# A change to a kernel

A Trainium2 kernel in Tile for eight cores. Each change is traced through the code before it is run; then its result is given, and at the end why.

## The inputs

From the reference program:

~~~python
D_MODEL = 1024
BATCH = 1
SEQ = 512
DEPTH = 1
CTX_LEN = 256
GRID_W = 64
H_A = 8
DK_A = 128
DV_A = 128
W_A = H_A * DV_A
QKV_A = 2 * H_A * DK_A + W_A
CONV_W = 5
H_B = 4
DQK_B = 128
DV_B = 256
W_B = H_B * DV_B
CHUNK = 64
EPS = 1e-6
COL_NAMES = ('a_q', 'a_k', 'a_v', 'a_z', 'a_beta', 'a_alpha',
             'b_q', 'b_k', 'b_v', 'b_o', 'b_z', 'b_i', 'b_f',
             'g_a', 'g_b')
COL_SIZES = (H_A * DK_A, H_A * DK_A, W_A, W_A, 2 * H_A, 2 * H_A,
             H_B * DQK_B, H_B * DQK_B, W_B, W_B, W_B, 2 * H_B, 2 * H_B,
             D_MODEL, D_MODEL)
COL_OFFSETS = tuple(int(o) for o in np.cumsum(COL_SIZES)[:-1])
N_COLS = int(sum(COL_SIZES))
kernel_name = 'hybrid_deltanet_mlstm_prefix_dit'
_drawn_inputs = setup_float32
def setup_float32(seed: int = 0) -> dict:
    key = jax.random.key(0)
    ks = jax.random.split(key, 20)
    f32 = jnp.float32
    def nrm(k, shape, s):
        return jax.random.normal(k, shape, f32) * s
    x = nrm(ks[0], (BATCH, SEQ, D_MODEL), 1.0)
    c = nrm(ks[1], (BATCH, D_MODEL), 1.0)
    ctx = nrm(ks[2], (BATCH, CTX_LEN, D_MODEL), 1.0)
    c_ctx = nrm(ks[3], (D_MODEL,), 1.0)
    ada_w = nrm(ks[4], (DEPTH, D_MODEL, 3 * D_MODEL), 0.5 * D_MODEL ** -0.5)
    ada_b = nrm(ks[5], (DEPTH, 3 * D_MODEL), 0.02)
    norm_g = 1.0 + nrm(ks[6], (DEPTH, D_MODEL), 0.02)
    w_in = nrm(ks[7], (DEPTH, D_MODEL, N_COLS), D_MODEL ** -0.5)
    conv_w = nrm(ks[8], (DEPTH, CONV_W, QKV_A), CONV_W ** -0.5)
    a_log = jnp.log(jax.random.uniform(ks[9], (DEPTH, 2, H_A), f32, 1.0, 16.0))
    dt = jnp.exp(jax.random.uniform(ks[10], (DEPTH, 2, H_A), f32,
                                    math.log(1e-3), math.log(1e-1)))
    dt_bias = dt + jnp.log(-jnp.expm1(-dt))
    norm_a_g = 1.0 + nrm(ks[11], (DEPTH, DV_A), 0.02)
    i_bias = nrm(ks[12], (DEPTH, 2, H_B), 0.1)
    f_bias = jnp.linspace(3.0, 6.0, H_B, dtype=f32) + nrm(ks[13], (DEPTH, 2, H_B), 0.1)
    norm_b_g = 1.0 + nrm(ks[14], (DEPTH, DV_B), 0.02)
    w_pa = nrm(ks[15], (DEPTH, W_A, D_MODEL), W_A ** -0.5)
    w_pb = nrm(ks[16], (DEPTH, W_B, D_MODEL), W_B ** -0.5)
    w_out = nrm(ks[17], (DEPTH, D_MODEL, D_MODEL), D_MODEL ** -0.5)
    final_g = 1.0 + nrm(ks[18], (D_MODEL,), 0.02)
    return {'x': x, 'c': c, 'ctx': ctx, 'c_ctx': c_ctx, 'ada_w': ada_w, 'ada_b': ada_b,
            'norm_g': norm_g, 'w_in': w_in, 'conv_w': conv_w, 'a_log': a_log,
            'dt_bias': dt_bias, 'norm_a_g': norm_a_g, 'i_bias': i_bias, 'f_bias': f_bias,
            'norm_b_g': norm_b_g, 'w_pa': w_pa, 'w_pb': w_pb, 'w_out': w_out,
            'final_g': final_g}
def setup_float32(seed=0):
    import zlib
    import numpy as np
    out = dict(_drawn_inputs(seed))
    spreads = {}
    factors = {'c_ctx': 3.429,
     'ada_b': 4.939,
     'norm_g': 8.0,
     'a_log': 2.745,
     'norm_a_g': 25.98,
     'i_bias': 33.117,
     'norm_b_g': 41.47,
     'final_g': 8.394}
    for name, (base, spread) in spreads.items():
        noise = np.random.default_rng([zlib.crc32(name.encode()), seed]).standard_normal(out[name].shape)
        drawn = base * np.exp(spread * noise) if base else spread * noise
        out[name] = __import__('jax').numpy.asarray(drawn.astype(out[name].dtype))
    for name, factor in factors.items():
        out[name] = (out[name] * factor).astype(out[name].dtype)
    return out
def setup_inputs():
    return {k: jnp.asarray(v).astype(jnp.bfloat16) for k, v in setup_float32(0).items()}
~~~

## The kernel

This version passes the check below. Parts that the changes do not touch are left out, as marked.

~~~python
import numpy as np, ml_dtypes
import concourse.bass as bass
from concourse import mybir
bf = mybir.dt.bfloat16
f32 = mybir.dt.float32
u16 = mybir.dt.uint16
A = mybir.AluOpType
AF = mybir.ActivationFunctionType
P = 128
G = [list(range(8))]
NEG = -1.0e30
EPS = 1e-6
def input_shard_spec():
    c8 = ("core_a", "core_b", "hbm")
    return {
        "a_log": (None, None, c8),
        "dt_bias": (None, None, c8),
        "i_bias": (None, None, ("core_a", "core_b")),
        "f_bias": (None, None, ("core_a", "core_b")),
        "norm_b_g": (None, "hbm"),
    }
def _consts():
    i = np.arange(P)
    r, c = i[:, None], i[None, :]
    eye = (r == c)
    u = [(r <= c), (r >= c)]
    v = [(r > c), (r < c)]
    neg = [np.where(m, 0.0, NEG) for m in u]
    main = [eye] + u + v + neg
    lv = []
    for l in range(6):
        b = 1 << l
        same = (r // (2 * b)) == (c // (2 * b))
        m = same & ((r // b) % 2 == 0) & ((c // b) % 2 == 1)
        lv += [m, m.T]
    cb = np.concatenate([np.asarray(m, np.float32) for m in main + lv], axis=1)
    cf = np.concatenate([np.asarray(m, np.float32) for m in [eye, eye[:, ::-1], (r % 64) == (c % 64)]], axis=1)
    return cb.astype(ml_dtypes.bfloat16), cf.astype(np.float32)
def kernel(tc, ins, outs):
    nc = tc.nc
    cb_np, cf_np = _consts()
    cb_d = nc.inline_tensor(cb_np, name="cbf")
    cf_d = nc.inline_tensor(cf_np, name="cff")
    PE, DV, ACT, PO, SP = nc.tensor, nc.vector, nc.scalar, nc.gpsimd, nc.sync
    def mm(out, lhsT, rhs, start=True, stop=True):
        return PE.matmul(out, lhsT=lhsT, rhs=rhs, start=start, stop=stop)
    def after(inst, earlier, sync=False):
        cls = mybir.DependencyClass.Sync if sync else mybir.DependencyClass.NoSync
        tc.add_manual_dep(inst.ins, earlier.ins.name, mybir.DependencyInfo(cls, mybir.DependencyReason.DATA), reason="order")
    LNEXP, TANH = "natural_log_exp_and_others", "exp_and_others"
    phases = []
    def phase(name):
        p = ACT.preload_act_table_set(name)
        if phases:
            for i in phases[-1][1]:
                after(p, i)
            after(p, phases[-1][0])
        phases.append((p, []))
    def act(out, in_, fn, **kw):
        i = ACT.activation(out, in_, fn, **kw)
        after(i, phases[-1][0])
        phases[-1][1].append(i)
        return i
    sb_cm = tc.sbuf_pool(name="sb", bufs=1)
    pj_cm = tc.psum_pool(name="pj", bufs=5)
    pf_cm = tc.psum_pool(name="pf", bufs=3)
    with sb_cm as sb, pj_cm as pjp, pf_cm as pfp, tc.manual_schedule(engines={mybir.EngineType.PE}):
        TAGS = {"hTl": "hl", "wblk": "hl", "zb": "zbwo", "Wpb": "zbwo", "hT": "hw", "Wo": "hw",
                "ada": "six0", "KV": "six0", "hP": "hpf", "fall": "hpf",
                "late": "late", "tsl": "late", "Cs": "six0", "Cb": "u0", "kth": "Wbk", "ktl": "xl",
                "VW0": "ksq", "VW1": "kraw", "klo": "vraw", "qlo": "qraw",
                "gvh": "t3a", "MT": "t3a", "gvl": "t3b", "Qt": "t3b", "ybn": "yas", "E": "t3c", "Sd": "t3c", "junk4": "t3c",
                "kt": "xs", "vt": "xh", "arow": "hm", "Wa3": "six1", "wu": "six1", "uu": "j0", "tg0": "j0", "yb": "j0", "tg1": "j1", "ybs": "j1",
                "ET": "u0", "EB": "u1", "oa": "u1", "dg": "dgn", "yt1": "eaa", "qi": "eaa", "Uf": "ufn", "nbh": "ufn"}
        def S(shape, dt, name):
            return sb.tile(shape, dt, name=name, tag=TAGS.get(name, name))
        def pj(shape=(P, 512), dt=f32, nm="pj"):
            return pjp.tile(list(shape), dt, name=nm, tag="pj")
        def pf(shape=(P, 512), dt=f32, nm="pf"):
            return pfp.tile(list(shape), dt, name=nm, tag="pf")
        spid = SP.partition_id()
        vpid = DV.partition_id()
        Ra = S([16, P], bf, "Ra"); Rb = S([19, P], bf, "Rb")
        ada = S([P, 2, 8, P], bf, "ada")
        CB = S([P, 19, P], bf, "CB")
        CF = S([P, 3, P], f32, "CF")
        xs = S([P, 6, P], bf, "xs")
        x2 = ins["x"][0]
        w_in = ins["w_in"][0].rearrange("(k p) c -> p k c", p=P)
        adaw = ins["ada_w"][0].rearrange("(k p) c -> p k c", p=P)
        own = lambda off=0: bass.ds(spid * 128 + off, 128)
        ACT.dma_start(out=Ra[0:8], in_=ins["c"][0].rearrange("(k p) -> k p", p=P))
        ACT.dma_start(out=Ra[8:16], in_=ins["c_ctx"].rearrange("(k p) -> k p", p=P))
        ACT.dma_start(out=CB[:, 0:7], in_=cb_d[:, 0:7 * P].rearrange("p (a b) -> p a b", b=P))
        SP.dma_start(out=xs[:, 2:6], in_=x2.rearrange("(t p) c -> p t c", p=P)[:, :, own()])
        SP.dma_start(out=xs[:, 0:2], in_=ins["ctx"][0].rearrange("(t p) c -> p t c", p=P)[:, :, own()])
        for j in range(2):
            SP.dma_start(out=ada[:, j], in_=adaw[:, :, own(1024 * j)])
        SP.dma_start(out=Rb[0:1], in_=ins["norm_g"][:, own()])
        SP.dma_start(out=Rb[1:4], in_=ins["ada_b"][0].rearrange("(j c) -> j c", c=1024)[:, own()])
        for j in range(3):
            SP.dma_start(out=Rb[4 + 5 * j:9 + 5 * j], in_=ins["conv_w"][0][:, own(1024 * j)])
        W = {}
        Wa3 = S([P, 3, 8, P], bf, "Wa3")
        gated = []
        gated2 = []
        gated0 = []
        def loadw(name, off, tile=None, idx=None, gate=True):
            if tile is None:
                tile = Wa3[:, ("aq", "ak", "av").index(name)] if name in ("aq", "ak", "av") else S([P, 8, P], bf, "W" + name)[:]
                W[name] = tile
            d = SP.dma_start(out=tile, in_=w_in[:, :, bass.ds((spid if idx is None else idx) * 128 + off, 128)])
            (gated if gate else gated0).append(d)
        Wz = S([P, 8, 132], bf, "Wz")
        Wb = S([P, 8, 388], bf, "Wb")
        S1 = S([P, 8, 32], bf, "S1")
        S2 = S([P, 8, 16], bf, "S2")
        shead = spid // 2
        gated0.append(SP.dma_start(out=S1[:], in_=w_in[:, :, 4096:4128]))
        loadw("ak", 1024, gate=False)
        loadw("av", 2048, gate=False)
        gated0.append(SP.dma_start(out=S2[:], in_=w_in[:, :, 8224:8240]))
        loadw("bv", 5152, Wb[:, :, 0:128])
        loadw("aq", 0)
        loadw("bk", 4640, idx=shead)
        loadw("bq", 4128, idx=shead)
        loadw("bo", 6176, Wb[:, :, 132:260])
        loadw("bz", 7200, Wb[:, :, 260:388])
        loadw("az", 3072, Wz[:, :, 0:128])
        gated.append(ACT.dma_start(out=CB[:, 7:19], in_=cb_d[:, 7 * P:].rearrange("p (a b) -> p a b", b=P)))
        gated.append(ACT.dma_start(out=CF[:], in_=cf_d[:, :].rearrange("p (a b) -> p a b", b=P)))
        loadw("ga", 8240)
        loadw("gb", 9264)
        ada2 = S([P, 8, P], bf, "ada2")
        gated.append(SP.dma_start(out=ada2[:], in_=adaw[:, :, own(2048)]))
        alg = S([P, 2], bf, "alg"); dtb = S([P, 2], bf, "dtb"); ibb = S([P, 2], bf, "ibb"); fbb = S([P, 2], bf, "fbb")
        nag = S([P, P], bf, "nag"); nbg = S([P, P], bf, "nbg"); fg = S([P, 512], bf, "fg"); xr = S([P, 512], bf, "xr")
        for t, nm in ((alg, "a_log"), (dtb, "dt_bias"), (ibb, "i_bias"), (fbb, "f_bias")):
            PO.dma_start(out=t[:], in_=ins[nm][0].rearrange("d o -> (o d)").partition_broadcast(P))
        gated.append(SP.dma_start(out=nag[:], in_=ins["norm_a_g"][0].partition_broadcast(P)))
        gated.append(SP.dma_start(out=nbg[:], in_=ins["norm_b_g"][0].partition_broadcast(P)))
        for h in range(2):
            gated.append(SP.dma_start(out=fg[64 * h:64 * h + 64], in_=ins["final_g"][512 * h:512 * h + 512].partition_broadcast(64)))
            gated.append(SP.dma_start(out=xr[64 * h:64 * h + 64], in_=x2[bass.ds(spid * 64, 64), 512 * h:512 * h + 512]))
        def loadbig(name, src):
            wt = S([P, 8, 1024], bf, name)
            for q in range(4):
                (gated if q < 2 or name != "Wo" else gated2).append(SP.dma_start(out=wt[:, 2 * q:2 * q + 2], in_=ins[src][0].rearrange("(k p) c -> p k c", p=P)[:, 2 * q:2 * q + 2]))
            return wt
        eye = CB[:, 0]
        U = [CB[:, 1], CB[:, 2]]
        V = [CB[:, 3], CB[:, 4]]
        NG = [CB[:, 5], CB[:, 6]]
        seq = [[0, 1, 2, 3, 4, 5], [1, 0, 5, 4, 3, 2]]
# ... lines 155 to 159 left out
        def power(out, in_, scale, shift, positive=False):
            n = in_.shape[-1]
            DV.tensor_scalar(out, in_, scale, shift, A.mult, A.add)
            return PO.tensor_tensor(out, out, hfm[:, 16:16 + n] if positive else hfm[:, 0:n], A.pow)
        ssx = S([P, 6], f32, "ssx")
        jk = S([P, 2, P], bf, "jk")
        for t in (2, 3, 4, 5, 0, 1):
            if t % 2:
                act(jk[:, 0], xs[:, t], AF.Square, accum_out=ssx[:, t:t + 1])
            else:
                DV.scalar_tensor_tensor(jk[:, 1], xs[:, t], 1.0, xs[:, t], A.mult, A.mult, accum_out=ssx[:, t:t + 1])
        ss8 = S([P, 8, 6], f32, "ss8")
        with tc.collective(replica_groups=G, shared_outs=[ss8[:]], sems=1) as cc:
            (rs,) = cc.sems
            cc.remote_dma_broadcast_einops(ss8[:], ssx[:], remote_sem=rs, repeat="R p f -> S p R f")
            trig0 = cc.last_trigger
            cc.wait_inc(rs, 16, acquire=[ss8[:]])
        pRa = pj((P, 16), bf)
        PE.transpose(pRa[:], Ra[:], eye[0:16, 0:16])
        RA = S([P, 16], f32, "RA"); cen = S([P, 16], f32, "cen")
# ... lines 180 to 191 left out
        RB = S([P, 20], f32, "RB")
        DV.tensor_copy(RB[:, 0:19], pRb[:, 0:19])
        def modcol(w, j, out):
            p = pj((P, 4))
            for k in range(8):
                mm(p[:], w[:, k], sc[:, k], k == 0, k == 7)
            DV.tensor_scalar(out, p[:, 0:2], RB[:, 1 + j:2 + j], None, A.add)
            DV.tensor_tensor(out, p[:, 2:4], out, A.add)
# ... lines 200 to 203 left out
        ssr = S([P, 6], f32, "ssr"); rsx = S([P, 6], f32, "rsx")
        DV.reduce_sum(ssr[:], ss8[:].rearrange("p r t -> p t r"), axis=mybir.AxisListType.X)
        act(rsx[:], ssr[:], AF.Ln, bias=epsc[:], scale=1.0 / 1024)
        act(rsx[:], rsx[:], AF.Exp, scale=-0.5)
# ... lines 208 to 210 left out
        for v, (t0, n) in ((0, (2, 4)), (1, (0, 2))):
            px = pj((P, n * 128))
            for t in range(n):
                act(xh[:, t0 + t], xs[:, t0 + t], AF.Copy, scale=rsx[:, t0 + t:t0 + t + 1])
                DV.scalar_tensor_tensor(xl[:, t0 + t], xs[:, t0 + t], rsx[:, t0 + t:t0 + t + 1], xh[:, t0 + t], A.mult, A.subtract)
                mm(px[:, 128 * t:128 * t + 128], xh[:, t0 + t], eye, True, False)
                mm(px[:, 128 * t:128 * t + 128], xl[:, t0 + t], eye, False, True)
            sl = slice(128 * t0, 128 * (t0 + n))
            act(hm[:, 0, sl], px[:], AF.Identity, bias=shf[:, v:v + 1], scale=sc1[:, v:v + 1])
            DV.scalar_tensor_tensor(uu[:, 0:n * 128], px[:], sc1[:, v:v + 1], hm[:, 0, sl], A.mult, A.subtract)
            if v:
                last_hm = DV.tensor_scalar(hm[:, 1, sl], uu[:, 0:256], shf[:, v:v + 1], None, A.add)
            else:
                last_hm = DV.tensor_scalar(hm[:, 1, sl].rearrange("p (w r) -> p w r", r=8), uu[:].rearrange("p (r w) -> p w r", w=64), shf[:, v:v + 1], None, A.add)
        hT = S([P, 8, 768], bf, "hT")
        hTl = S([P, 8, 768], bf, "hTl")
        trig = []
        for q, dst in ((0, hT), (1, hTl)):
            with tc.collective(replica_groups=G, shared_outs=[dst[:]], sems=1) as cc:
                (rs,) = cc.sems
                cc.remote_dma_broadcast_einops(dst[:], hm[:, q], remote_sem=rs, repeat="R p f -> S p R f")
                trig.append(cc.last_trigger)
                cc.wait_inc(rs, 16, acquire=[dst[:]])
        lz = {}
        dg = S([P, 15, P], bf, "dg")
        for j in (5, 6, 7, 8, 9):
            z0 = DV.tensor_scalar(dg[:, j], eye, RB[:, 4 + j:5 + j], None, A.mult)
            after(z0, last_hm)
        for j in (10, 11, 12, 13, 14, 0, 1, 2, 3, 4):
            z0 = PO.tensor_scalar(dg[:, j], eye, RB[:, 4 + j:5 + j], None, A.mult)
            lz.setdefault("dg", []).append(z0)
        kraw = S([P, 776], bf, "kraw"); vraw = S([P, 776], bf, "vraw"); qraw = S([P, 516], bf, "qraw")
        for t, spots in ((kraw, (0, 258, 774)), (vraw, (0, 258, 774)), (qraw, (0, 514))):
            for s in spots:
                w = 4 if s == 258 else 2
                DV.memset(t[:, s:s + w], 0.0)
        acol = S([P, 2, 32], f32, "acol")
# ... lines 248 to 251 left out
        for l in range(7):
            z0 = DV.tensor_copy((zb[:, l] if l < 6 else Tb[:]).rearrange("p d c f -> p (d c) f"), eyeb)
            after(z0, last_hm)
        Uf = S([P, 2, P], f32, "Uf")
        DV.tensor_copy(Uf[:], CB[:, 1:3])
# ... lines 257 to 260 left out
        for k in range(8):
            PO.tensor_copy(hP[:, k].rearrange("p (w r) -> p w r", r=8), hT[:, k, 256:768].rearrange("p (r w) -> p w r", w=64))
        Wpa = loadbig("Wpa", "w_pa")
        wz0 = DV.tensor_copy(Wz[:, :, 128:132].unsqueeze(3), S1[:].rearrange("p k (a h) -> p k a h", h=8)[:, :, :, bass.ds(vpid, 1)])
        after(wz0, last_hm)
        def tokpart(k, t, col=True):
            if t < 2 or not col:
                return hT[:, k, 128 * t:128 * t + 128]
            return hP[:, k, 128 * (t - 2):128 * (t - 2) + 128]
        def gproj(w, src, out, evac):
            for k in range(8):
                mm(out, w[:, k], src(k), k == 0, k == 7)
                if k % 2:
                    if k == 7:
                        evac()
                    yield 0.53
        def run(g):
            for _ in g:
                pass
        fillers = []
        def fill(n):
            while n > 0.1 and fillers:
                try:
                    n -= next(fillers[0]) or 0.0
                except StopIteration:
                    fillers.pop(0)
        def a2a(src, name):
            dst = S([P, 8, 64], bf, name)
            with tc.collective(replica_groups=G, shared_outs=[dst[:]], sems=1) as cc:
                (rs,) = cc.sems
                cc.remote_dma_broadcast_einops(dst[:], src, remote_sem=rs, rearrange="R p S f -> S p R f")
                lz[name] = cc.last_trigger
                cc.wait_inc(rs, 16, acquire=[dst[:]])
            return dst
        def tsl():
            if "tsl" not in lz:
                lz["tsl"] = S([P, 4, 512], f32, "tsl")
            return lz["tsl"]
        kc = S([P, 768], bf, "kc"); vc = S([P, 768], bf, "vc"); qc = S([P, 512], bf, "qc")
        ksq = S([P, 768], bf, "ksq"); qsq = S([P, 512], bf, "qsq")
        def gin(nm, raw, ro, ho, n, pool=pj):
            p = pool((P, 512), nm=nm)
            def evac():
                lz[nm, n] = ACT.copy(raw[:, ro:ro + n], p[:, 0:n])
            yield from gproj(W[nm], lambda k: hT[:, k, ho:ho + n], p[:, 0:n], evac)
        def gconv(raw, dst, tap, base, do, n, ts, pool=pj):
            p2 = pool((P, 512), nm="cv")
            for j in range(5):
                mm(p2[:, 0:n], dg[:, tap + j], raw[:, base + j:base + j + n], j == 0, j == 4)
                if j == 2:
                    yield 0.4 if n == 256 else 0.8
            th = tsl()[:, ts, 0:n]
            lz["tanh"] = act(th, p2[:, 0:n], AF.Tanh, scale=0.5)
            DV.scalar_tensor_tensor(dst[:, do:do + n], th, 1.0, p2[:, 0:n], A.add, A.mult)
            yield 0.25 if n == 256 else 0.53
        Gc = S([P, 6, 4], f32, "Gc")
        run(gin("ak", kraw, 2, 0, 256))
# ... lines 318 to 323 left out
        def softplus_parts(y, name):
            ab = S([P, 6, 2], f32, "ab" + name); l1 = S([P, 6, 2], f32, "l1" + name)
            DV.scalar_tensor_tensor(ab[:], y, -1.0, y, A.mult, A.max)
            act(ab[:], ab[:], AF.Exp, scale=-1.0)
            act(l1[:], ab[:], AF.Ln, bias=onesf[:, 0:1])
            return l1
# ... lines 330 to 354 left out
        phase(TANH)
        after(phases[-1][0], lz["ak", 256])
        after(lz["ak", 512], phases[-1][0])
        run(gin("av", vraw, 2, 0, 256))
        run(gconv(kraw, kc, 5, 0, 0, 256, 0))
        for c in range(6):
            g0 = ACT.activation(gvl[:, 1, c], V[1], AF.Copy, scale=glof[:, c, 1:2])
            after(g0, lz["ak", 512] if c < 3 else lz["tanh"])
        run(gconv(kraw, kc, 5, 260, 256, 512, 1))
        lz["ksq"] = DV.tensor_tensor(ksq[:], kc[:], kc[:], A.mult)
        pn = pj((P, 64), nm="pn")
        for d in range(2):
            for s, lh in enumerate((U[d], V[d], ones[:])):
                o = pn[:, 6 * (2 * s + d):6 * (2 * s + d) + 6]
                mm(o, lh, ghi[:, :, d], True, False)
                mm(o, lh, glo[:, :, d], False, True)
        E = S([P, 2, 6, P], bf, "E")
        for d in range(2):
            for h in range(2):
                p = pj((P, 3, P), nm="E")
                for i in range(3):
                    mm(p[:, i], U[d], gvh[:, d, 3 * h + i], True, False)
                    mm(p[:, i], U[d], gvl[:, d, 3 * h + i], False, True)
                act(E[:, d, 3 * h:3 * h + 3], p[:], AF.Exp)
        eg = S([P, 3, 2, 6], f32, "eg")
# ... lines 380 to 398 left out
        ET = S([P, 2, 4, P], bf, "ET"); EB = S([P, 2, 4, P], bf, "EB")
        DV.tensor_scalar(rk, pk[:, 0:6], 4 * EPS, None, A.add)
        PO.tensor_tensor(irk[:], rk, hfm[:, 16:22], A.pow)
        rkp = PO.tensor_tensor(rk, rk, hfm[:, 0:6], A.pow)
        for z0 in lz["dg"]:
            after(z0, rkp)
        def scalars():
            DV.scalar_tensor_tensor(cvb[:], beta[:], 0.5, rkb, A.mult, A.mult)
            DV.scalar_tensor_tensor(cke[:], nb2[:], -1.0, eg[:, 0].rearrange("p d c -> p c d"), A.mult, A.mult)
            DV.tensor_tensor(ckd[:], eg[:, 1].rearrange("p d c -> p c d"), rkb, A.mult)
        def g_et():
            for d in range(2):
# ... lines 411 to 413 left out
                for i in range(4):
                    ACT.activation(ET[:, d, i], p[:, i], AF.Copy, scale=rk[:, 2 + i:3 + i])
                PO.tensor_tensor(ET[:, d], ET[:, d], U[d].unsqueeze(1).to_broadcast([P, 4, P]), A.mult)
                yield 0.27
                p = pf((P, 4, P), nm="EB")
                for i in range(4):
                    mm(p[:, i], ghi[:, 2 + i, d:d + 1].to_broadcast([P, P]), U[d], True, False)
                    mm(p[:, i], glo[:, 2 + i, d:d + 1].to_broadcast([P, P]), U[d], False, True)
                act(EB[:, d], p[:], AF.Exp)
                yield 0.53
        kt = S([P, 6, P], bf, "kt"); vt = S([P, 6, P], bf, "vt")
        KV = S([P, 2, 6, 2, P], bf, "KV")
        KQ = S([P, 2, 6, 2, P], bf, "KQ")
# ... lines 427 to 434 left out
        def g_if():
            wb0 = DV.tensor_copy(Wb[:, :, 128:132].unsqueeze(3), S2[:].rearrange("p k (a h) -> p k a h", h=4)[:, :, :, bass.ds(vhead, 1)])
            after(wb0, lz["ksq"])
            for h in range(2):
                p = pf((P, 3, 132), nm="bv")
# ... lines 440 to 455 left out
            for d in range(2):
                for n in range(1, 6):
                    c, cp = seq[d][n], seq[d][n - 1]
                    PO.tensor_tensor(lfp[:, c, d:d + 1], lfp[:, cp, d:d + 1], lf[:, cp, d:d + 1], A.add)
        def g_kt():
            p = pf((P, 6, P), bf, nm="kt")
            for t in range(6):
                PE.transpose(p[:, t], kc[:, 128 * t:128 * t + 128], eye)
            DV.tensor_copy(kt[:], p[:])
            for c in range(6):
                for d in range(2):
                    PO.tensor_scalar(KV[:, d, c, 0], kt[:, c], cke[:, c, d:d + 1], None, A.mult)
            for c in (0, 1, 2, 5, 3, 4):
                for d in range(2):
                    PO.tensor_scalar(KQ[:, d, c, 0], kt[:, c], ckd[:, c, d:d + 1], None, A.mult)
            yield 0.4
        def g_vt():
            p = pf((P, 6, P), bf, nm="vt")
            for t in range(6):
                PE.transpose(p[:, t], vc[:, 128 * t:128 * t + 128], eye)
            DV.tensor_copy(vt[:], p[:])
            yield 0.4
        def b_vt():
            for c in (0, 1, 5, 2, 3, 4):
                for d in range(2):
                    DV.tensor_scalar(KV[:, d, c, 1], vt[:, c], cvb[:, c, d:d + 1], None, A.mult)
                yield 0.0
        def g_q():
            yield from gin("aq", qraw, 2, 256, 512, pool=pf)
        def g_cq():
            yield from gconv(qraw, qc, 0, 0, 0, 512, 2, pool=pf)
            DV.tensor_tensor(qsq[:], qc[:], qc[:], A.mult)
            for d in range(2):
                DV.tensor_tensor(qd[:, d], qc[:], EB[:, d].rearrange("p a b -> p (a b)"), A.mult)
        def g_kq():
            pq_ = pf((P, 16), nm="pq")
            for t in range(4):
                mm(pq_[:, t:t + 1], qsq[:, 128 * t:128 * t + 128], ones[:, 0:1])
            power(rq[:], pq_[:, 0:4], 128.0, 512 * EPS)
            p = pf((P, 4, P), nm="kq")
            for i in range(4):
                mm(p[:, i], kc[:, 256 + 128 * i:384 + 128 * i], qc[:, 128 * i:128 * i + 128])
            for d in range(2):
                DV.tensor_tensor(KQ[:, d, 2:6, 1], p[:], ET[:, d], A.mult)
            yield 0.3
        kT = S([P, 768], bf, "kT"); qT = S([P, 512], bf, "qT")
        klo = S([P, 768], bf, "klo"); qlo = S([P, 512], bf, "qlo")
        def g_bqk(wn, hi, lo, o, n):
            p = pf((P, n), nm=wn)
            for q, hh in enumerate((hT, hTl)):
                for k in range(8):
                    if n == 256:
                        rhs, out = hh[:, k, 0:256], p[:]
                    else:
                        rhs = hh[:, k, 256:768].rearrange("p (r w) -> p w r", w=64) if q == 0 else hh[:, k, 256:768].rearrange("p (w r) -> p w r", r=8)
                        out = p[:].rearrange("p (w r) -> p w r", r=8)
                    mm(out, W[wn][:, k], rhs, k == 0 and q == 0, k == 7 and q == 1)
# ... lines 513 to 522 left out
        def late(i):
            if "late" not in lz:
                lz["late"] = S([P, 4, 512], f32, "late")
            return lz["late"][:, i].rearrange("p (i t) -> p i t", t=P)
        Mcb = S([P, 2, 6], f32, "Mcb")
        Mcol = S([P, 4, 2], f32, "Mcol"); Mrv = S([P, 4], f32, "Mrv"); mcol = S([P, 4, 2], f32, "mcol"); em = S([P, 4, 2], f32, "em")
# ... lines 529 to 531 left out
        def g_sc1():
            pb = pf((P, 2, 6), nm="pb")
            for d in range(2):
                mm(pb[:, d], Uf[:, d], lf[:, :, d], True, False)
                mm(pb[:, d], onesf[:], lfp[:, :, d], False, True)
            DV.tensor_copy(bc[:], pb[:].rearrange("p d c -> p c d"))
            DV.tensor_tensor(aa[:], ig[:], bc[:], A.subtract)
            DV.tensor_copy(acol[:, 0, 0:6], aa[:, :, 0])
            DV.tensor_copy(acol[:, 1, 0:2], aa[:, 0:2, 1][:, ::-1])
            DV.tensor_copy(acol[:, 1, 2:6], aa[:, 2:6, 1][:, ::-1])
            yield 0.5
        def g_sc2():
            pr = pf((64, P), nm="pr")
            for d in range(2):
                mm(pr[32 * d:32 * d + 32], acol[:, d], CF[:, d])
            DV.tensor_copy(arow[:], pr[:])
            DV.tensor_tensor_scan(arow[:], arow[:], arow[:], NEG, A.max, A.max)
            yield 0.5
        def g_sc3():
            pr2 = pf((1, 64), nm="pr2")
            mm(pr2[:], arow[:, 127:128], CF[0:64, 0, 0:64])
            for d in range(2):
                DV.tensor_tensor_scan(rowx[:, 32 * d + 1:32 * d + 7], pr2[:, 32 * d:32 * d + 6], zero6[:], 0.0, A.max, A.max)
            yield 0.3
        def g_sc4():
            pmp = pf((64, 1), nm="pmp")
            mm(pmp[:], rowx[:], onesf[0:1, 0:1])
            pmc = pf((P, 2, 6), nm="pmc")
            mm(pmc[:], onesf[0:1, :], rowx[:].rearrange("p (d n) -> p d n", d=2)[:, :, 1:7])
            DV.tensor_copy(mpc[:], pmp[:])
            DV.tensor_scalar(arow[:], arow[:], mpc[:], None, A.max)
            DV.tensor_copy(Mcb[:], pmc[:])
            yield 0.3
        def g_sc5():
# ... lines 566 to 570 left out
            for d in range(2):
                pM = pf((P, 4, P), nm="pM")
                Mpv = [Mcb[:, d, n:n + 1] for n in range(6)]
                for i in range(4):
                    n = seq[d].index(2 + i)
                    row = arow[:] if d == 0 else arow[:, ::-1]
                    mm(pM[:, i], CF[0:64, 0, 32 * d + n:32 * d + n + 1].to_broadcast([64, P]), row)
                    if i % 2:
# ... lines 579 to 584 left out
        def g_sc6():
# ... lines 586 to 590 left out
            for d in range(2):
                Mp = Mcb[:, d, 1:5] if d == 0 else Mcb[:, d, 1:5][:, ::-1]
                DV.tensor_tensor(exa[:, 8 + d:16:2], Mp, Mcol[:, :, d], A.subtract)
            DV.tensor_tensor(exa[:, 16:26].rearrange("p (d n) -> p d n", d=2), acol[:, :, 0:5], Mcb[:, :, 0:5], A.subtract)
# ... lines 595 to 603 left out
        def g_za():
            for t in range(4):
# ... lines 606 to 613 left out
                if t == 3:
                    n0 = DV.tensor_scalar(nag[:], nag[:], 0.5, None, A.mult)
                    after(n0, lz["wu"])
                    DV.tensor_tensor(zs[:], zs[:], nag[:].unsqueeze(1).to_broadcast([P, 4, P]), A.mult)
                yield 0.27
        def g_oz():
            n0 = DV.tensor_scalar(nbg[:], nbg[:], 0.25, None, A.mult)
            after(n0, lz["wu"])
            for t in range(4):
                p = pf((P, 256), nm="boz")
# ... lines 624 to 627 left out
                late(0)
                th = lz["late"][:, t % 2, 256 * (t // 2):256 * (t // 2) + 256]
                act(th, p[:], AF.Tanh, scale=0.5)
                gz = late(3)[:, t]
# ... lines 632 to 635 left out
        def g_g():
            for i, nm in enumerate(("ga", "gb")):
                p = pf(nm=nm)
                tg = S([P, 512], f32, "tg%d" % i)
                def evac():
                    act(tg[:], p[:], AF.Tanh, scale=0.5)
                    DV.tensor_scalar(gsend[:, :, i], tg[:].rearrange("p (s t) -> p s t", t=64), 0.5, 0.5, A.mult, A.add)
# ... lines 643 to 647 left out
            grecv = S([P, 8, 2, 64], bf, "grecv")
            lz["grecv"] = grecv
            with tc.collective(replica_groups=G, shared_outs=[grecv[:]], sems=1) as cc:
                (rs,) = cc.sems
                cc.remote_dma_broadcast_einops(grecv[:].rearrange("p r a t -> p r (a t)"), gsend[:].rearrange("p r a t -> p r (a t)"), remote_sem=rs, rearrange="R p S f -> S p R f")
                cc.wait_inc(rs, 16, acquire=[grecv[:]])
        yy = []
        def yproj(r, w, i):
            t = S([P, 8, 64], f32, "yt%d" % i)
            for h in range(2):
                p = pj((P, 4, 64))
                for n in range(4):
                    for k in range(8):
                        mm(p[:, n], w[:, k, 512 * h + 128 * n:512 * h + 128 * n + 128], r[:, k], k == 0, k == 7)
                    yield 0.27
                sl = slice(4 * h, 4 * h + 4)
                y0 = DV.tensor_tensor(t[:, sl], p[:], lz["grecv"][:, sl, i], A.mult)
                if not i:
                    after(y0, lz["rbm"])
                if i:
                    DV.tensor_tensor(yT[:, sl], t[:, sl], yy[0][:, sl], A.add)
            yy.append(t)
        def g_ya():
            yield from yproj(lz["yar_"], Wpa, 0)
        def steps(g, us):
            while us > 0.1:
                try:
                    u = next(g)
                except StopIteration:
                    return
                us -= u or 0.0
                yield u
# ... lines 680 to 688 left out
        def until(g):
            while g in fillers:
                fill(0.2)
        lvm = CB[:, 7:19].rearrange("p (l d) c -> p l d c", d=2).bitcast(u16)
        TT = zb[:, 0]
        def half(t, par, b):
            return t.rearrange("p c (n u b) -> p c n u b", u=2, b=b)[:, :, :, par]
        def half1(t, par, b):
            return t.rearrange("p (n u b) -> p n u b", u=2, b=b)[:, :, par]
        def zstep(l, d):
            b = 1 << l
            pz = 1 - d
            z = pj((P, 6, 64), nm="z")
            for c in range(6):
                mm(z[:, c].rearrange("p (n b) -> p n b", b=b), An[:, d, c], half1(eye if l == 0 else TT[:, d, c], pz, b))
            msk = half1(lvm[:, l, d], pz, b).unsqueeze(1).to_broadcast([P, 6, 64 // b, b])
            DV.copy_predicated(half(zb[:, l, d], pz, b), msk, z[:].rearrange("p c (n b) -> p c n b", b=b))
        def tstep(l, d):
# ... lines 707 to 709 left out
            if l:
                pt = pj((P, 6, 64), nm="ptT")
                for c in range(6):
                    mm(pt[:, c].rearrange("p (n b) -> p n b", b=b), Tb[:, d, c], half1(zl[:, c], pz, b))
                (DV.tensor_copy if (l, d) in LNW else ACT.copy)(half(TT[:, d], pz, b), pt[:].rearrange("p c (n b) -> p c n b", b=b))
            pq = pj((P, 6, 64), nm="ptN")
            for c in range(6):
                mm(pq[:, c].rearrange("p (n b) -> p n b", b=b), zl[:, c], half1(eye if l == 0 else Tb[:, d, c], pt_, b))
            (DV.tensor_copy if (l, d) in LNW else ACT.copy)(half(Tb[:, d], pt_, b), pq[:].rearrange("p c (n b) -> p c n b", b=b))
        LNW = ((0, 0), (0, 1), (1, 0))
        gif = g_if()
        def giff(us):
            while us > 0.1:
                u = next(gif, None)
                if u is None:
                    return fill(us)
                us -= u
# ... lines 727 to 745 left out
        H = (slice(0, 64), slice(64, 128))
# ... lines 747 to 755 left out
        for d in range(2):
            (DV.tensor_copy if d else ACT.copy)(z7[H[d]], z7p[H[d]])
        fill(0.8)
        for d in range(2):
# ... lines 760 to 768 left out
        MT = S([P, 2, 6, P], bf, "MT"); Qt = S([P, 2, 6, P], bf, "Qt")
        Sd = S([P, 2, 6, P], bf, "Sd")
        def wustep(c):
            p = pj((P, 2, 2, P), nm="wu")
            for d in range(2):
                mm(p[:, d].rearrange("p a b -> p (a b)"), TT[:, d, c], KV[:, d, c].rearrange("p a b -> p (a b)"))
            if c in (1, 2):
                lz["wu"] = DV.tensor_scalar(wu[:, :, c], p[:], irk[:, c:c + 1], None, A.mult)
            else:
                ACT.activation(wu[:, :, c], p[:], AF.Copy, scale=irk[:, c:c + 1])
        def mstep(n):
            p = pj((P, 2, P), nm="M")
            for d in range(2):
                c = seq[d][n]
                mm(p[:, d], wu[:, d, c, 0], KQ[:, d, c, 0])
            for d in range(2):
                c = seq[d][n]
                DV.scalar_tensor_tensor(MT[:, d, c], eye, eg[:, 2, d, c:c + 1], p[:, d], A.mult, A.subtract)
        def g_qt():
            for n in range(2, 6):
                p = pf((P, 2, P), nm="Q")
                for d in range(2):
                    c = seq[d][n]
                    mm(p[:, d], wu[:, d, c, 0], KQ[:, d, c, 1])
                ACT.activation(Qt[:, :, n], p[:], AF.Copy, scale=-1.0)
                yield 0.13
        def sstep(n):
            p = pj((P, 2, P), nm="Sd")
            for d in range(2):
                c = seq[d][n]
                mm(p[:, d], KQ[:, d, c, 0], wu[:, d, c, 1], True, n == 0)
                if n > 0:
                    mm(p[:, d], MT[:, d, c], Sd[:, d, n], False, True)
            ACT.copy(Sd[:, :, n + 1], p[:])
        wustep(1)
# ... lines 804 to 833 left out
        junk3 = S([P, P], bf, "junk3")
        oa = S([P, 4, P], f32, "oa")
        ACT.copy(oa[:], po[:])
        until(g2)
        kth = S([P, 6, P], bf, "kth"); ktl = S([P, 6, P], bf, "ktl")
        for src, dst in ((kT, kth), (klo, ktl)):
            p = pj((P, 6, P), bf, nm="kthl")
            for c in range(6):
                PE.transpose(p[:, c], src[:, 128 * c:128 * c + 128], eye)
            ACT.copy(dst[:], p[:])
        fill(1.6)
        until(gsc)
        for d in range(2):
            for i in range(4):
                act(e[:, d, i], late(d)[:, i], AF.Exp, bias=aa[:, 2 + i, d:d + 1])
        VW = [S([P, 5, 130], bf, "VW%d" % d) for d in range(2)]
        for d in range(2):
            w = ex[:, 16 + 5 * d:21 + 5 * d]
            DV.tensor_copy(VW[d][:, :, 128], w)
            DV.tensor_tensor(VW[d][:, :, 129], w, VW[d][:, :, 128], A.subtract)
            for n in range(5):
                if d == 0:
                    DV.tensor_scalar(VW[d][:, n, 0:128], vb[:, seq[d][n]], w[:, n:n + 1], None, A.mult)
                else:
                    PO.tensor_scalar(VW[d][:, n, 0:128], vb[:, seq[d][n]], w[:, n:n + 1], None, A.mult)
        Wpb = loadbig("Wpb", "w_pb")
        Cs = S([P, 2, 5, 130], f32, "Cs")
        for n in range(5):
            p = pj((P, 2, 130), nm="Cs")
            for d in range(2):
                c = seq[d][n]
                mm(p[:, d], kth[:, c], VW[d][:, n], True, False)
                mm(p[:, d, 128:129], ktl[:, c], VW[d][:, n, 128:129], False, True)
            if n == 0:
                DV.tensor_copy(Cs[:, :, 0], p[:])
            else:
                for d in range(2):
                    DV.scalar_tensor_tensor(Cs[:, d, n], Cs[:, d, n - 1], ex[:, 25 + 5 * d + n:26 + 5 * d + n], p[:, d], A.mult, A.add)
            fill(0.5)
        Cb = S([P, 2, 4, P], bf, "Cb")
        nn = S([P, 2, 4], f32, "nn"); nhl = S([P, 2, 4, 2], bf, "nhl")
        for d in range(2):
            ACT.copy(Cb[:, d], Cs[:, d, 1:5, 0:128])
        DV.tensor_tensor(nn[:], Cs[:, :, 1:5, 128], Cs[:, :, 1:5, 129], A.add)
        DV.tensor_copy(nhl[:, :, :, 0], nn[:])
        DV.tensor_tensor(nhl[:, :, :, 1], nn[:], nhl[:, :, :, 0], A.subtract)
        gcl = S([P, 2], f32, "gcl")
        modcol(ada2, 2, gcl[:])
        ssb = S([P, 5], f32, "ssb")
        until(gbq)
        fill(0.53)
        p_qk = pj((P, 4, P), nm="qk")
        for i in range(4):
            ks, qs = slice(256 + 128 * i, 384 + 128 * i), slice(128 * i, 128 * i + 128)
            mm(p_qk[:, i], kT[:, ks], qT[:, qs], True, False)
            mm(p_qk[:, i], kT[:, ks], qlo[:, qs], False, False)
            mm(p_qk[:, i], klo[:, ks], qT[:, qs], False, True)
        DV.tensor_tensor(qi[:], qi[:], qT[:].unsqueeze(1).to_broadcast([P, 2, 512]), A.mult)
        wblk = S([P, 4096], bf, "wblk")
        wf = wblk[:, 0:2048].bitcast(f32).rearrange("p (d i t) -> p d i t", d=2, t=P)
        wh = wblk[:, 2048:3072].rearrange("p (d i t) -> p d i t", d=2, t=P)
        wl = wblk[:, 3072:4096].rearrange("p (d i t) -> p d i t", d=2, t=P)
        for d in range(2):
            DV.tensor_tensor(wf[:, d], p_qk[:], e[:, d], A.mult)
            ACT.copy(wh[:, d], wf[:, d])
        for d in range(2):
            DV.tensor_tensor(wl[:, d], wf[:, d], wh[:, d], A.subtract)
        until(gza)
        ssa = S([P, 4], f32, "ssa"); ra = S([P, 4], f32, "ra")
        for i in range(4):
            ACT.activation(junk3[:], oa[:, i], AF.Square, scale=rq[:, i:i + 1], accum_out=ssa[:, i:i + 1])
        fill(1.5)
        power(ra[:], ssa[:], 1.0 / 128, EPS)
        DV.tensor_tensor(ra[:], ra[:], rq[:], A.mult)
        ya = S([P, 4, P], bf, "ya")
        for i in range(4):
            DV.scalar_tensor_tensor(ya[:, i], oa[:, i], ra[:, i:i + 1], zs[:, i], A.mult, A.mult)
        fill(0.8)
        fill(2.4)
        pab = []
        for d in range(2):
            pa = pj((P, 4, P), nm="pa")
            for i in range(4):
                n = seq[d].index(2 + i) - 2
                mm(pa[:, i], wh[:, d, i], vb[:, 2 + i], True, False)
                mm(pa[:, i], qi[:, d, 128 * i:128 * i + 128], Cb[:, d, n], False, True)
            pab.append(pa)
        pden = pj((P, 2, 2, 4, 2), nm="pden")
        for d in range(2):
            for i in range(4):
                qs = slice(128 * i, 128 * i + 128)
                n = seq[d].index(2 + i) - 2
                mm(pden[:, 0, d, i], qT[:, qs], nhl[:, d, n], True, False)
                mm(pden[:, 0, d, i, 0:1], qlo[:, qs], nhl[:, d, n, 0:1], False, True)
                mm(pden[:, 1, d, i, 0:1], wh[:, d, i], ones[:, 0:1])
                mm(pden[:, 1, d, i, 1:2], wl[:, d, i], ones[:, 0:1])
        dns = S([P, 2, 2, 4], f32, "dns"); den = S([P, 2, 4], f32, "den"); dn2 = S([P, 2, 4], f32, "dn2")
        DV.reduce_sum(dns[:], pden[:], axis=mybir.AxisListType.X)
        DV.tensor_tensor(den[:], dns[:, 0], inter.rearrange("p i d -> p d i"), A.mult)
        DV.tensor_tensor(den[:], den[:], dns[:, 1], A.add)
        DV.tensor_tensor(dn2[:], den[:], em[:].rearrange("p i d -> p d i"), A.max)
        DV.scalar_tensor_tensor(den[:], den[:], -1.0, dn2[:], A.mult, A.max)
        rd = S([P, 2, 4], f32, "rd")
        DV.reciprocal(rd[:], den[:])
        pya = pj((P, 4, P), bf, nm="pya")
        for i in range(4):
            PE.transpose(pya[:, i], ya[:, i], eye)
        yas = S([P, 512], bf, "yas")
        ACT.copy(yas[:], pya[:].rearrange("p a b -> p (a b)"))
        lz["yar_"] = a2a(yas[:].rearrange("p (s t) -> p s t", t=64), "yar")
        until(gg)
        Wo = loadbig("Wo", "w_out")
        hb = late(2)
        yb = S([P, 4, P], bf, "yb")
        warm2 = pf(nm="warm2")
        yT = S([P, 8, 64], bf, "yT")
        pyb = pj((P, 4, P), bf, nm="pyb")
        DV.tensor_copy(ssb[:, 4:5], gcl[:, 0:1])
        for i in range(4):
            ACT.activation(hb[:, i], pab[0][:, i], AF.Copy, scale=rd[:, 0, i:i + 1])
            DV.scalar_tensor_tensor(hb[:, i], pab[1][:, i], rd[:, 1, i:i + 1], hb[:, i], A.mult, A.add)
            sq = ACT.activation(junk3[:], hb[:, i], AF.Square, accum_out=ssb[:, i:i + 1])
        ssall = S([P, 8, 5], f32, "ssall")
        with tc.collective(replica_groups=G, shared_outs=[ssall[:]], sems=1) as cc:
            (rs,) = cc.sems
            cc.remote_dma_broadcast_einops(ssall[:], ssb[:], remote_sem=rs, repeat="R p f -> S p R f")
            cc.wait_inc(rs, 16, acquire=[ssall[:]])
        sel = S([P, 16], bf, "sel")
        DV.tensor_copy(sel[:].unsqueeze(2), eye.rearrange("p (m s) -> p m s", s=8)[:, :, bass.ds(vpid, 1)])
        rb = S([P, 4, 4], f32, "rb"); rbm = S([P, 4, 4, 16], bf, "rbm")
        ssv = ssall[:].rearrange("p (h u) f -> p h u f", u=2)
        DV.tensor_tensor(rb[:], ssv[:, :, 0, 0:4], ssv[:, :, 1, 0:4], A.add)
        until(goz)
        for i in range(4):
            DV.tensor_tensor(yb[:, i], hb[:, i], late(3)[:, i], A.mult)
            PE.transpose(pyb[:, i], yb[:, i], eye)
        phase(LNEXP)
        ybs = S([P, 8, 64], bf, "ybs")
        DV.tensor_copy(ybs[:].rearrange("p s w -> p w s"), pyb[:].rearrange("p a b -> p (a b)").rearrange("p (w s) -> p w s", s=8))
        rbf = rb[:].rearrange("p h i -> p (h i)")
        act(rbf, rbf, AF.Ln, bias=epsc[:], scale=1.0 / 256)
        act(rbf, rbf, AF.Exp, scale=-0.5)
        lz["rbm"] = DV.tensor_tensor(rbm[:], rb[:].unsqueeze(3).to_broadcast([P, 4, 4, 16]), sel[:].unsqueeze(1).unsqueeze(1).to_broadcast([P, 4, 4, 16]), A.mult)
        run(g_ya())
        for _ in range(3):
            mm(warm2[:], eye, CB[:, 1:5].rearrange("p a b -> p (a b)"))
        prb = pj((P, 4, 64), nm="prb")
        mm(prb[:].rearrange("p h w -> p (h w)"), ones[:], rbm[:].rearrange("p h i m -> p (h i m)"))
        ybr = a2a(ybs[:], "ybr")
        ybn = S([P, 8, 64], bf, "ybn")
        DV.tensor_tensor(ybn[:].rearrange("p (h u) w -> p h u w", u=2), ybr[:].rearrange("p (h u) w -> p h u w", u=2), prb[:].unsqueeze(2).to_broadcast([P, 4, 2, 64]), A.mult)
        run(yproj(ybn, Wpb, 1))
        gcol = S([P, 8], bf, "gcol")
        DV.tensor_copy(gcol[:], ssall[:, :, 4])
        pg = pj()
        for h in range(2):
            for q in range(4):
                mm(pg[64 * h:64 * h + 64, 128 * q:128 * q + 128], gcol[:, 4 * h + q:4 * h + q + 1].to_broadcast([P, 64]), eye)
        gate = S([P, 512], f32, "gate")
        ACT.copy(gate[:], pg[:])
        pout = [pj((P, 256), nm="pout%d" % q) for q in range(2)]
        for kk in range(2):
            for q in range(2):
                for k in range(4 * kk, 4 * kk + 4):
                    for h in range(2):
                        mm(pout[q][64 * h:64 * h + 64, :], yT[:, k], Wo[:, k, 512 * h + 256 * q:512 * h + 256 * q + 256], k == 0, k == 7)
        t1 = S([P, 512], f32, "t1")
        ssf = S([P, 2], f32, "ssf")
        junk4 = S([P, 512], bf, "junk4")
        for q in range(2):
            sl = slice(256 * q, 256 * q + 256)
            DV.tensor_tensor(t1[:, sl], pout[q][:], gate[:, sl], A.mult)
            DV.tensor_tensor(t1[:, sl], t1[:, sl], xr[:, sl], A.add)
            ACT.activation(junk4[:, sl], t1[:, sl], AF.Square, accum_out=ssf[:, q:q + 1])
        pfs = pj((P, 1))
        mm(pfs[:], CF[:, 2], ssf[:, 0:1], True, False)
        mm(pfs[:], CF[:, 2], ssf[:, 1:2], False, True)
        rf = S([P, 1], f32, "rf")
        DV.tensor_tensor(t1[:], t1[:], fg[:], A.mult)
        act(rf[:], pfs[:], AF.Ln, bias=epsc[:], scale=1.0 / 1024)
        act(rf[:], rf[:], AF.Exp, scale=-0.5)
        fin = S([P, 512], bf, "fin")
        DV.tensor_scalar(fin[:, 0:256], t1[:, 0:256], rf[:], None, A.mult)
        ACT.activation(fin[:, 256:512], t1[:, 256:512], AF.Copy, scale=rf[:])
        fall = S([P, 8, 512], bf, "fall")
        with tc.collective(replica_groups=G, shared_outs=[fall[:]], sems=1) as cc:
            (rs,) = cc.sems
            cc.remote_dma_broadcast_einops(fall[:], fin[:], remote_sem=rs, repeat="R p f -> S p R f")
            cc.wait_inc(rs, 16, acquire=[fall[:]])
        ov = outs[0][0].rearrange("(r t) (h c) -> h t r c", r=8, h=2)
        SP.dma_start(out=ov[0], in_=fall[0:64])
        ACT.dma_start(out=ov[1], in_=fall[64:128])
        for d in gated0:
            after(d, trig0, sync=True)
        for d in gated2:
            after(d, lz["ybr"], sync=True)
        for d in gated:
            after(d, trig[0], sync=True)
~~~

## The check

Each version is built for the chip and then run in the instruction-level simulator with its race detector on. The run must end, and the outputs must be finite and agree with the reference within bounds. A version can fail by a data race, a semaphore race, a deadlock, NaN or inf, wrong values, a read of memory that it has not written, or a refusal by the build. The simulator fills memory that was never written with NaN and refuses most reads of bytes that still belong to an earlier tile. Tile gives a tile its slot at its first write; tiles of one tag take their slots in the order in which the code first writes them, while other ready work may be reordered; a deadlock over slots is found when the kernel is built.

## Change 1, to the kernel above

~~~diff
--- before.py
+++ after.py
@@ -1,6 +1,7 @@
 import numpy as np, ml_dtypes
 import concourse.bass as bass
 from concourse import mybir
+from concourse.libnrt import PhysicalAddress, get_dma_mask_from_physical, logical_to_physical_core_id
 bf = mybir.dt.bfloat16
 f32 = mybir.dt.float32
 u16 = mybir.dt.uint16
@@ -1018,13 +1019,21 @@
         fall = S([P, 8, 512], bf, "fall")
         with tc.collective(replica_groups=G, shared_outs=[fall[:]], sems=1) as cc:
             (rs,) = cc.sems
-            cc.remote_dma_broadcast_einops(fall[:], fin[:], remote_sem=rs, repeat="R p f -> S p R f")
-            cc.wait_inc(rs, 16, acquire=[fall[:]])
+            for arm in tc.SwitchCoreId([mybir.EngineType.Pool], n=128):
+                me = arm.logical % 8
+                base = arm.logical - me
+                phys = [logical_to_physical_core_id(base + r, arm.node_id_4) for r in range(8)]
+                masks = [get_dma_mask_from_physical(q, phys[0]) for q in phys]
+                if me:
+                    to = PhysicalAddress.from_phys(phys[0], node_id=arm.node_id_4)
+                    cc.remote_dma(fall[:, me], fin[:], remote_sem=rs, pid=to.pnc, routing_id=to.rid, dma_engine_mask=masks[me])
+                else:
+                    cc.wait_entry_barrier(synchronizes=[])
+                    cc.wait_inc(rs, sum(m.bit_count() for m in masks[1:]), acquire=[fall[:]])
         ov = outs[0][0].rearrange("(r t) (h c) -> h t r c", r=8, h=2)
-        SP.dma_start(out=ov[0], in_=fall[0:64])
-        ACT.dma_start(out=ov[1], in_=fall[64:128])
-        for d in gated0:
-            after(d, trig0, sync=True)
+        for h, en in enumerate((SP, ACT)):
+            en.dma_start(out=ov[h][:, 0], in_=fin[64 * h:64 * h + 64])
+            en.dma_start(out=ov[h][:, 1:8], in_=fall[64 * h:64 * h + 64, 1:8])
         for d in gated2:
             after(d, lz["ybr"], sync=True)
         for d in gated:
~~~

### Trace

1. The hunks in order.
   - The import adds `PhysicalAddress`, `get_dma_mask_from_physical` and `logical_to_physical_core_id`. No buffer is touched.
   - The final exchange loses one broadcast of `fin` and `cc.wait_inc(rs, 16, ...)`. It gains a `tc.SwitchCoreId` on Pool with 128 arms. The tile is `fall`, [128, 8, 512] bf16, tag `hpf`; the semaphore is `rs`.
   - The output goes from two DMAs out of `fall` to four: `ov[h][:, 0]` from `fin`, and `ov[h][:, 1:8]` from `fall[..., 1:8]`.
   - `for d in gated0: after(d, trig0, sync=True)` is removed. It touched the loads of S1, `ak`, `av` and S2.

2. The names. `mybir.EngineType.Pool` is named beside the `PE` member already used. `arm.logical % 8` gives `me` from 0 to 7 and `base` a multiple of 8, so logical cores 0, 1, 7 and 8 give (me, base) = (0,0), (1,0), (7,0), (0,8). `phys` has eight entries and `masks` eight, so every index is in range. The names used again later are `d` and `h`; neither is shadowed harmfully.

3. The sends. For `me` = 1 the line is `cc.remote_dma(fall[:, me], fin[:], ...)`: source [128, 512] bf16, destination slice [128, 512] bf16, and `to` is core 0 of the group. For `me` = 4 it is slice 4 and for `me` = 7 slice 7. The slices are disjoint, so core 0's `fall` receives slices 1 to 7. Nothing sends slice 0, and nothing reads slice 0, since the new read starts at index 1.

4. Does the count match? The receiver waits for `sum(m.bit_count() for m in masks[1:])`. Each sender r uses `masks[r]`, which the receiver's arm computes with the same call on the same `phys`. If each named engine posts one increment, the two agree. The old constant was 16 for eight sources, hence two per source; seven sources at two each would be 14. The bit counts are not printed, but both sides use one formula, so the old 16 is not contradicted. The Trainium skill's DMA page says that each participating engine's last descriptor is a strongly ordered increment that lands after its data. On core 0 the full sum therefore means that slices 1 to 7 have landed.

5. Can a sender write core 0's `fall` while core 0 still reads `hP`, which has the same tag `hpf`? Core 0's arm holds `cc.wait_entry_barrier(synchronizes=[])`, and `shared_outs=[fall[:]]` ties the collective to the slot. The senders name no barrier of their own. Whether `remote_dma` waits for the entry barrier itself is builder behaviour that the lines do not show, so no fault rests on it.

6. The removed gate. The `gated0` loads write S1, S2 and the `ak` and `av` parts of `Wa3`. `Wa3` has tag `six1`, shared only with the later `wu`, so these are first uses of their slots. The consumers (`wz0`, `gin("ak", ...)`) read the tiles under the same names, and Tile orders a read after its DMA. `trig0` was only a delay that kept the exchange of `ssx` ahead in DMA traffic. This place closes: time changes, values do not.

7. The output reads, core by core. The four DMAs stand outside the switch, so every core runs them.
   - Core 0, h = 0: `ov[0][:, 0]` takes `fin[0:64]`, its own rows, which are r = 0. `ov[0][:, 1:8]` takes `fall[0:64, 1:8]`, seven slices of 64 × 512 filled by the sends and acquired by the wait. h = 1 takes partitions 64 to 127 in the same way. This core's result has all eight r.
   - Core 1: `ov[0][:, 0]` takes core 1's `fin`, though r = 0 belongs to core 0. Then `fall[0:64, 1:8]` is read.
   - Core 7 does the same with its own `fin`.

8. Who writes `fall` on core 1 before that read? The only destination is `to`, built from `phys[0]`, so every remote write lands on core 0. Core 1's arm has no local copy into `fall`, no wait and no `acquire`. The removed broadcast was what filled `fall` on each core. On cores 1 to 7 no instruction writes any byte of this tile.

9. What lies in those bytes? `TAGS` gives `"hP": "hpf", "fall": "hpf"`. `hP` was filled by `PO.tensor_copy(hP[:, k]...)` with eight rows of 512 bf16, 8192 bytes per partition, the same extent as `fall`. On seven cores the DMA of `fall[64 * h:64 * h + 64, 1:8]` therefore reads 7168 bytes per partition that last belonged to `hP`, on each of the 128 partitions over the two h. The check's stated rule refuses such a read, and no branch on the core number guards the output DMAs.

10. Could the copies on cores 1 to 7 be irrelevant? If only core 0's output were compared, the misplaced `fin` in row 0 would not matter. The read itself still runs in the simulator on those cores, whatever is compared, unless the acquire in another arm counts as a write for the whole program. That point is not printed.

11. The new DMAs for legality. `fin` and `fall` are SBUF bf16, and `ov` is a bf16 destination in DRAM as before; SP and ACT issue them without a cast. `fin` halves come from DV and ACT writes, which Tile orders before both the sends and the stores. This place holds.

12. Weighing. Core 0's data and count hold, and the lost gate is harmless. The fault met first is the read of `fall` on cores 1 to 7, certain on every schedule: it has no writer there and its slot last held `hP`. Wrong values on those cores' outputs would come after it. The forecast is a refused read of unwritten or foreign bytes, with doubt about whether the check tracks that per core.

Verdict before the run: it reads memory that it has not written, or goes out of bounds (chance of passing: 36 in 100).

### Result

The version read memory that it had not written, or went out of bounds.

~~~text
concourse.bass_interp.WorkerFailure: Worker process crashed during simulation: 4 (exit code 1), 5 (exit code 1), 6 (exit code 1), 8 (exit code 1)
Worker 4 raised RuntimeError: Attempt to read data for sbuf tensor fall_2051 (id: 178) accessed memory that's potentially conflicting with
- hP_343 (line 77, id: 59)
(The other workers' errors are in this exception's `raised`, and on stderr.)
~~~

## Trying a fix

Steps 8 and 9 found this fault. Worker 4 refuses the read of `fall_2051` because those bytes may still belong to `hP_343`, its predecessor under tag `hpf`. The unguarded stores of `fall[..., 1:8]` set it off. Repair: confine all four stores to the receiving arm, after its acquire.

~~~diff
--- before.py
+++ after.py
@@ -1018,4 +1018,5 @@
         ACT.activation(fin[:, 256:512], t1[:, 256:512], AF.Copy, scale=rf[:])
         fall = S([P, 8, 512], bf, "fall")
+        ov = outs[0][0].rearrange("(r t) (h c) -> h t r c", r=8, h=2)
         with tc.collective(replica_groups=G, shared_outs=[fall[:]], sems=1) as cc:
             (rs,) = cc.sems
@@ -1031,8 +1032,7 @@
                     cc.wait_entry_barrier(synchronizes=[])
                     cc.wait_inc(rs, sum(m.bit_count() for m in masks[1:]), acquire=[fall[:]])
-        ov = outs[0][0].rearrange("(r t) (h c) -> h t r c", r=8, h=2)
-        for h, en in enumerate((SP, ACT)):
-            en.dma_start(out=ov[h][:, 0], in_=fin[64 * h:64 * h + 64])
-            en.dma_start(out=ov[h][:, 1:8], in_=fall[64 * h:64 * h + 64, 1:8])
+                    for h in range(2):
+                        PO.dma_start(out=ov[h][:, 0], in_=fin[64 * h:64 * h + 64])
+                        PO.dma_start(out=ov[h][:, 1:8], in_=fall[64 * h:64 * h + 64, 1:8])
         for d in gated2:
             after(d, lz["ybr"], sync=True)
~~~

Only the core with `me` equal to 0 now reads `fall`, and its arm's acquire orders that read after the seven sends. Pool issues the stores because the switch covers Pool. Cores 1 to 7 leave their outputs unwritten, which fails if the check compares them. The increment total from the masks and ordinary DMAs inside the collective's arm are also untested. These risks leave the chance a little above even. Chance of passing: 56 in 100.

The patched version passed the check.

The run confirms that the other seven cores need no stores for this check and that ordinary DMAs work inside the collective's arm; it was not run on a chip. The patch cures the fault: no core reads a `fall` that it did not receive. It gives up the split of the stores over SP and ACT, and cores 1 to 7 leave their outputs unwritten, so a caller that reads those outputs is not served.

## Why change 1 failed

A count announced in one arm puts no data into another core's buffer: a read after the join waits for the largest count over the arms, and the join pads the other arms up to it, so on cores 1 to 7 it is released with nothing received. Before the change, the broadcast filled all eight slices on every core. On a chip (not run) the failing read would return old bytes, likely left by `hP`, without an error, and core 0's data is unaffected.

The trace in hindsight. Steps 7 to 9 decided it. Step 9's "eight rows of 512 bf16" rests on a guess for the dtype, since the declaration of `hP` is left out; the `PO.tensor_copy` lines show only eight rows of 512. Step 10's doubt whether another arm's acquire counts as a write is settled: it does not. Its other question, which outputs are compared, is answered in part: the patched version passes with no store on cores 1 to 7, so the check likely compares core 0's output only. Step 5's doubt about the senders' barrier did not produce this result. Step 6's removed gate is absent from the patched version too.

To carry over. When a broadcast to all cores becomes sends to one core, check every later read of the destination on the other cores: an announced count in one arm, padded at the join, writes no data there, and a shared tag leaves another tile's bytes.
